# A change to a kernel

A Trainium2 kernel in raw Bass. Each change is traced through the code before it is run; then its result is given, and at the end why.

## The inputs

From the reference program:

~~~python
D_MODEL = 1024
BATCH = 1
SEQ = 512
DEPTH = 2
DEC_BATCH = 1
DEC_SEQ = 32
PAST_LEN = 1024
CHUNK = 64
POOL_WINDOWS = (2, 4, 8, 16)
POOL_GROUPS = len(POOL_WINDOWS)
POOL_WIDTH = D_MODEL // 2
POOL_GD = POOL_WIDTH // POOL_GROUPS
POOL_BUF = max(POOL_WINDOWS) - 1
RET_HEADS = 4
RET_DK = D_MODEL // 8
RET_DV = D_MODEL // 8
RET_WIDTH = RET_HEADS * RET_DV
N_BRANCH = 2
IN_WIDTH = POOL_WIDTH + 4 * RET_WIDTH + N_BRANCH * D_MODEL
D_FF = ((8 * D_MODEL // 3 + 127) // 128) * 128
N_MOD = 9
ROPE_BASE = 10000.0
EPS = 1e-6
kernel_name = "hybrid_pool_retention_streaming_step"
F32 = jnp.float32
_drawn_inputs = setup_inputs
def setup_inputs(seed: int = 0) -> dict:
    key = jax.random.key(seed)
    ks = jax.random.split(key, 24)
    D = D_MODEL
    def nrm(k, shape, s):
        return jax.random.normal(k, shape, jnp.float32) * s
    return {
        "x_prompt": nrm(ks[0], (BATCH, SEQ, D), 1.0),
        "x_sample": nrm(ks[1], (DEC_BATCH, DEC_SEQ, D), 1.0),
        "c_prompt": nrm(ks[2], (BATCH, D), 1.0),
        "c_sample": nrm(ks[3], (DEC_BATCH, D), 1.0),
        "cache_pool": nrm(ks[4], (DEPTH, DEC_BATCH, POOL_BUF, POOL_WIDTH), 1.0),
        "state_ret": nrm(ks[5], (DEPTH, DEC_BATCH, RET_HEADS, RET_DK, RET_DV), 0.3),
        "w_ada": nrm(ks[6], (DEPTH, D, N_MOD * D), 0.5 * D ** -0.5),
        "b_ada": nrm(ks[7], (DEPTH, N_MOD * D), 0.01),
        "norm_g": 1.0 + nrm(ks[8], (DEPTH, 3, D), 0.1),
        "w_up1": nrm(ks[9], (DEPTH, D, 2 * D_FF), D ** -0.5),
        "w_down1": nrm(ks[10], (DEPTH, D_FF, D), D_FF ** -0.5),
        "w_up2": nrm(ks[11], (DEPTH, D, 2 * D_FF), D ** -0.5),
        "w_down2": nrm(ks[12], (DEPTH, D_FF, D), D_FF ** -0.5),
        "w_in": nrm(ks[13], (DEPTH, D, IN_WIDTH), D ** -0.5),
        "pool_map": nrm(ks[14], (DEPTH, POOL_GROUPS, POOL_GD, POOL_GD), POOL_GD ** -0.5),
        "pool_scale": 1.0 + nrm(ks[15], (DEPTH, POOL_WIDTH), 0.1),
        "w_pool_out": nrm(ks[16], (DEPTH, POOL_WIDTH, D), POOL_WIDTH ** -0.5),
        "ret_gn": 1.0 + nrm(ks[17], (DEPTH, RET_WIDTH), 0.1),
        "w_ret_out": nrm(ks[18], (DEPTH, RET_WIDTH, D), RET_WIDTH ** -0.5),
        "w_o": nrm(ks[19], (DEPTH, D, D), D ** -0.5),
        "final_g": 1.0 + nrm(ks[20], (D,), 0.1),
    }
def setup_inputs(seed=0):
    import zlib
    import numpy as np
    out = dict(_drawn_inputs(seed))
    spreads = {}
    factors = {'ret_gn': 3.525}
    for name, (base, spread) in spreads.items():
        noise = np.random.default_rng([zlib.crc32(name.encode()), seed]).standard_normal(out[name].shape)
        drawn = base * np.exp(spread * noise) if base else spread * noise
        out[name] = __import__('jax').numpy.asarray(drawn.astype(out[name].dtype))
    for name, factor in factors.items():
        out[name] = (out[name] * factor).astype(out[name].dtype)
    return out
~~~

## The kernel

This version passes the check below. Parts that the changes do not touch are left out, as marked.

~~~python
from contextlib import ExitStack
import numpy as np
import concourse.bass as bass
from concourse import mybir
ALU = mybir.AluOpType
ACT = mybir.ActivationFunctionType
F32 = mybir.dt.float32
F32R = mybir.dt.float32r
P = 128
D = 1024
TP, TS = 512, 32
T = TP + TS
HT = T // 2
KD = D // P
DEPTH = 2
FF = 2816
HK = FF // P // 2
# ... lines 18 to 26 left out
CHUNKS = 6
# ... lines 28 to 34 left out
K_ID, K_ONE, K_EPS, K_COS, K_SIN = 0, 128, 256, 258, 258 + T
# ... lines 36 to 41 left out
K_ALL = K_INV + GROUPS * 16
RING = 3
DIRECT = 16
# ... lines 45 to 53 left out
    if step_[0] in ("qk", "v", "pool", "map", "g"):
        SLOTS[step_] = len(SLOTS) % 2
def moved(layer, stage):
# ... lines 57 to 63 stand in the diff
    def at(self, more=0):
        return self.n + more
    def step(self, k=1):
        self.n += k
def halves(ap):
    return ap.rearrange("p (h t) -> p h t", h=2)
def trunk_kernel(nc, x_prompt, x_sample, c_prompt, c_sample, cache_pool, state_ret, w_ada, b_ada,
# ... lines 71 to 74 left out
    with ctx:
        def sb(name, shape, dt=F32, stack=ctx):
            return stack.enter_context(nc.sbuf_tensor(name, [P, *shape], dt))
        def sem(name):
            return ctx.enter_context(nc.semaphore(name))
        x = sb("x", [KD, T])
        h_hi, h_lo = sb("h_hi", [KD, T], F32R), sb("h_lo", [KD, T], F32R)
        raw = [sb(f"raw{p}", [SLOT]) for p in range(2)]
        w_hi = [sb(f"w_hi{p}", [SLOT], F32R) for p in range(2)]
# ... lines 84 to 89 stand in the diff
        c_by = sb("c_by", [KD, 2])
        mod_s = sb("mod_s", [24, 2])
        coef = sb("coef", [SETS, 3, KD, 2])
# ... lines 93 to 96 left out
        acted = sb("acted", [2, 2, HT])
        prod = sb("prod", [2, 2, HT])
        with ExitStack() as st:
            rows_in = sb("rows_in", [DEPTH, 2, P], stack=st)
            x_in = sb("x_in", [TOK, D], stack=st)
            y_out = sb("y_out", [2, D], stack=st)
            mod_row = sb("mod_row", [4, 512], stack=st)
            c_rows = sb("c_rows", [P], stack=st)
            more_raw = [sb(f"more_raw{n}", [2, 512], stack=st) for n in range(FIRST_RING - RING)]
        with ExitStack() as st:
# ... lines 107 to 112 stand in the diff
                k = sb("k", [HEADS, T], stack=st2)
                v = sb("v", [TOK, HEADS * DK], stack=st2)
                yp_hi, yp_lo = sb("yp_hi", [GROUPS, T], F32R, st2), sb("yp_lo", [GROUPS, T], F32R, st2)
                with ExitStack() as st3:
# ... lines 117 to 120 left out
                    first = sb("first", [16], stack=st3)
# ... lines 122 to 126 left out
            ry_hi, ry_lo = sb("ry_hi", [HEADS, T], F32R, st), sb("ry_lo", [HEADS, T], F32R, st)
        acc = ctx.enter_context(nc.psum_tensor("acc", [P, 4, 512], F32))
        ps_mod = ctx.enter_context(nc.psum_tensor("ps_mod", [P, 512], F32))
        ps_misc = ctx.enter_context(nc.psum_tensor("ps_misc", [P, 512], F32))
        ps_sum = ctx.enter_context(nc.psum_tensor("ps_sum", [P, 2, 512], F32))
        ident = const[:, K_ID:K_ID + P]
        cos, sin = const[:, K_COS:K_COS + T], const[:, K_SIN:K_SIN + T]
        eps = const[:, K_EPS:K_EPS + 1]
# ... lines 135 to 143 left out
        c_landed = sem("c_landed")
        c_turned = sem("c_turned")
# ... lines 146 to 153 stand in the diff
        rows_copied = sem("rows_copied")
        c_ok = sem("c_ok")
# ... lines 156 to 197 left out
        def mod_cols(s, j=0, n=24):
            return ps_mod[:, 48 * s + 2 * j:48 * s + 2 * (j + n)].rearrange("p (j g) -> p j g", g=2)
# ... lines 200 to 214 left out
        def tallies(count):
            return [Tally() for _ in range(count)]
        @block.sync
        def _(sp):
            unit, = tallies(1)
            for n, t in enumerate((c_prompt, c_sample)):
                sp.dma_start(c_rows[n * KD:(n + 1) * KD, :], t.rearrange("a (k f) -> (a k) f", f=P)).then_inc(c_landed, 16)
            def load(p, first_part, second_part):
                if unit.n >= 2:
                    sp.wait_ge(w_split, unit.at(-1))
# ... lines 225 to 240 left out
            def ffn(layer, w_up, w_down, begun=0):
                for half in range(2):
                    for n in range(HK):
                        if half or n >= begun:
                            up((half + n) % 2, w_up, layer, half * HK + n)
                    for n in range(KD):
                        rows((half + 1 + n) % 2, w_down, layer, half * HK, HK, n * P, P)
            def direct(n):
                if n >= FIRST_RING:
                    sp.wait_ge(ada_used, n - FIRST_RING + 1)
                sp.dma_start(first_raw[n % FIRST_RING][:, :, :], ada_source(0, n // 4, n % 4))\
                    .then_inc(ada_first[n % FIRST_RING], 16)
            def layer_loads(layer):
# ... lines 254 to 292 left out
                ffn(layer, w_up2, w_down2)
            for layer in range(DEPTH):
# ... lines 295 to 304 left out
        def _(pool):
            rounded, squared, added = tallies(3)
            def odd_h(q):
                kk, half = q % KD, q // KD
                own = slice(half * HT, (half + 1) * HT)
                rounded.step(2)
                pool.wait_ge(h_rounded, rounded.at())
                pool.tensor_tensor(h_lo[:, kk, own], scaled_x(q), h_hi[:, kk, own].bitcast(F32), ALU.subtract)\
                    .then_inc(h_ready[1], 1)
            def add_squares(first):
                squared.step(2)
                for n in range(1, KD - 1):
                    pool.wait_ge(x_squared, squared.at(n - 1))
                    if n >= 2:
                        pool.wait_ge(sq_added, added.at())
                    pool.tensor_tensor(sq_sum, square_of(0) if n == 1 else sq_sum, square_of(n), ALU.add)\
                        .then_inc(sq_added, 1)
                    added.step()
                squared.step(KD - 2 if first else KD - 1)
            def turn(first=False, last=False):
                add_squares(first)
                if not last:
                    for q in range(1, 2 * KD, 2):
                        odd_h(q)
            def window_sums(g, layer):
                pool.wait_ge(tails_ok, layer * 2 + (g // 2 + 1))
# ... lines 331 to 333 left out
                for n in range(g + 1):
                    if n:
                        pool.wait_ge(doubled, layer * 10 + (g * (g + 1) // 2 + n))
                    dst = win[n % 2]
# ... lines 338 to 352 stand in the diff
                turn()
                for g in range(GROUPS):
                    window_sums(g, layer)
                turn()
                bring(layer, 2)
# ... lines 358 to 365 stand in the diff
                pe.wait_ge(w_split, unit.at(1))
                unit.step()
# ... lines 368 to 372 left out
            def product(out, ws, xs, nk, ready=None):
                for kk in range(nk):
                    if ready is not None and kk in (0, nk - 1):
                        pe.wait_ge(u_ready, ready + (2 * kk if kk else 2 * nk - 4))
                    for n, (a, b) in enumerate(((0, 0), (0, 1), (1, 0))):
                        last = mm(out, ws(a, kk), xs(b, kk), start=(kk == 0 and n == 0),
# ... lines 379 to 386 left out
            def unit_half(p, hf, bank, follow=False, second=False):
                w = w_view(p, "p (b k n) -> p b k n", SLOT, b=2, k=KD)
                take(bank)
                if follow:
                    for kk in range(KD):
# ... lines 392 to 395 left out
                        for b in range(2):
                            for n, (c, d) in enumerate(((0, 0), (0, 1), (1, 0))):
                                last = mm(acc[:, 2 * bank + b, 0:HT], w[c][:, b, kk, :],
# ... lines 399 to 408 left out
            def block_unit(p, place=None):
                begin_unit()
                w = w_view(p, "p (b k n) -> p b k n", SLOT, b=2, k=KD)
                for hf in range(2):
# ... lines 413 to 415 left out
                                       parts(h_hi, h_lo, hf), KD)
                    done(hf, last)
# ... lines 418 to 435 stand in the diff
                if c == 2:
                    pe.wait_ge(row_copied, 1)
                for kp in range(4):
                    n = 4 * c + kp
                    pe.wait_ge(ada_first[n % FIRST_RING], 16 * (n // FIRST_RING + 1))
                    for e in range(2):
                        last = mm(first_bank(c)[0:2, :], c_by[:, 2 * kp + e, :], first_raw[n % FIRST_RING][:, e, :],
                                  start=(kp == 0 and e == 0), stop=(kp == 3 and e == 1))
                    last.then_inc(ada_used, 1)
            def turn_rows():
                pe.wait_ge(row_copied, DIRECT // 4)
                for j in range(DIRECT):
# ... lines 448 to 454 stand in the diff
                    added.step(KD - 2)
                    pe.wait_ge(sq_added, added.at())
                    squares.step(KD - 1)
                else:
                    squares.step()
                    pe.wait_ge(x_squared, squares.at())
                for hf in hfs:
                    last = mm(ps_sum[:, hf, 0:HT], const[:, K_ONE:K_ONE + P], src[:, cols(hf)],
                              start=(part == 0), stop=(part == 1))
                    if part == 1:
# ... lines 465 to 467 left out
            pe.matmul(ps_mod[:, 0:2 * KD], c_rows[0:2 * KD, :], ident[0:2 * KD, 0:2 * KD], is_transpose=True,
# ... lines 469 to 471 left out
            for kk in range(KD):
                p = kk % 2
                take(p)
                for b in range(JB):
                    pe.matmul(acc[:, 2 * p, b * P:(b + 1) * P], x_in[:, b, kk * P:(kk + 1) * P], ident,
                              is_transpose=True, start=True, stop=True)
                done(p, pe.matmul(acc[:, 2 * p + 1, 0:TS], x_in[0:TS, JB, kk * P:(kk + 1) * P], ident[0:TS, 0:TS],
                                  is_transpose=True, start=True, stop=True))
            pe.wait_ge(rows_landed, 16 * 6 * DEPTH)
            for layer in range(DEPTH):
                pe.matmul(ps_sum[:, 1, layer * 192:layer * 192 + R_ALL], rows_in[0:R_ALL, layer, 0, :],
                          ident[0:R_ALL, 0:R_ALL], is_transpose=True, start=True, stop=True)
                n = R_CACHE
                last = pe.matmul(ps_sum[:, 1, layer * 192 + R_ALL:layer * 192 + R_ALL + n], rows_in[0:n, layer, 1, :],
                                 ident[0:n, 0:n], is_transpose=True, start=True, stop=True)
# ... lines 487 to 489 left out
            def ffn(todo):
                for half in range(2):
                    place = half * (2 * HK + KD) - 4
                    for n in range(HK):
                        if half == 0 and n == 0:
                            begin_unit()
                            unit_half(0, 0, 0, follow=True)
                            pe.wait_ge(second_begun, seconds.at(1))
                            seconds.step()
                            unit_half(1, 0, 1, second=True)
                            unit_half(0, 1, 0, follow=True)
                            unit_half(1, 1, 1)
                        elif half or n > 1:
                            block_unit((half + n) % 2, (todo, place + 2 * n))
                    place += 2 * HK
                    u_first = u_t.at(1)
                    u_t.step(2 * HK)
                    for n in range(KD):
                        begin_unit()
                        w = w_view((half + 1 + n) % 2, "p (k n) -> p k n", HK * P, k=HK)
                        take(n % 2)
                        for hf in range(2):
                            last = product(acc[:, 2 * (n % 2) + hf, 0:HT], lambda a, kk: w[a][:, kk, :],
                                           parts(u_hi, u_lo, hf), HK,
                                           u_first + hf if n == 0 else None)
                            if half and n == KD - 1 and hf == 0:
                                done(1, last)
                                column_sum(0, 0, 1)
                                column_sum(1, 0)
                        done(n % 2, last)
                        mods(todo, place + n)
            def head(hd):
                own = slice(hd * DK, (hd + 1) * DK)
                take(0)
                pe.wait_ge(acc_free[1], pair1.at(0))
                for b in range(JB):
                    pe.matmul(acc[:, 0, b * P:(b + 1) * P], k[:, hd, b * P:(b + 1) * P], ident,
                              is_transpose=True, start=True, stop=True)
# ... lines 528 to 532 left out
                def values(b):
                    mask_t.step()
                    pe.wait_ge(masked_ok, mask_t.at())
                    pe.matmul(ps_sum[:, 0, b * P:TP], v[:, b, own], masked[:, b % 2, 0:TP - b * P],
                              start=(b == 0), stop=(b == JB - 1))
                if hd == 0:
                    layers.step()
                    pe.wait_ge(s_landed, layers.at() * 16)
                scores(0)
                if hd < 2:
                    tails.step()
                    pe.wait_ge(tails_ok, tails.at())
                scores(1)
                pe.wait_ge(y_copied, y_t.at(1))
# ... lines 547 to 555 left out
                pe.wait_ge(masked_ok, mask_t.at())
# ... lines 557 to 560 left out
                pe.wait_ge(acc_free[0], pair0.at(1))
# ... lines 562 to 565 left out
            def group_sum():
                gn_t.step()
                pe.wait_ge(gn_split, gn_t.at())
# ... lines 569 to 574 left out
            def middle():
                for kind, n in MID:
# ... lines 577 to 584 left out
                    if kind == "pool":
                        pe.wait_ge(acc_free[1], pair1.at(1))
# ... lines 587 to 602 left out
                    elif kind == "map":
                        begin_unit()
                        w = w_view(slot, "p (g n) -> p g n", 2 * P, g=2)
                        for e in range(2):
                            g = 2 * n + e
                            yp_t.step()
                            pe.wait_ge(yp_ready, yp_t.at())
# ... lines 610 to 619 left out
                for mh in range(2):
                    def gate_out(i):
                        block_unit(0)
                        pe.wait_ge(side_ready, side_t.at())
# ... lines 624 to 632 left out
                    side_t.step(8)
                    pe.wait_ge(side_ready, side_t.at(-2))
                    def outs(i):
                        for e in range(2):
                            begin_unit()
                            w = w_view(e, "p (k n) -> p k n", 4 * 256, k=4)
                            for b in range(2):
# ... lines 640 to 650 left out
                                for kk in range(4):
                                    if kk == 3:
                                        pe.wait_ge(side_ready, side_t.at())
                                    for hf in range(2):
                                        for n, (c, d) in enumerate(((0, 0), (0, 1), (1, 0))):
                                            last = mm(acc[:, 2 * b + hf, 0:HT], w[c][:, kk, b * P:(b + 1) * P],
                                                      (m_hi, m_lo)[d][:, kk, cols(hf)],
                                                      start=(kk == 0 and n == 0), stop=(kk == 3 and n == 2))
                                done(b, last)
# ... lines 660 to 665 stand in the diff
            column_sum(1, 0, 1)
            for layer in range(DEPTH):
# ... lines 668 to 670 left out
                ffn(moved(layer, 0))
                layers_begun[0] = 1
                middle()
                ffn(moved(layer, 2))
            column_sum(1, 1)
            for t in range(TOK):
                if t in (0, 2):
                    h0.step(KD)
                    pe.wait_ge(h_ready[0], h0.at())
# ... lines 680 to 684 left out
                for kk in range(KD):
                    last = pe.matmul(acc[0:rows, 2 * p + kk // 4, (kk % 4) * P:(kk % 4 + 1) * P],
                                     x[:, kk, t * P:t * P + rows], ident, is_transpose=True, start=True, stop=True)
# ... lines 688 to 694 stand in the diff
            for p in range(2):
                act.sem_inc(s_out[p], 32)
            for p in range(2):
                act.sem_inc(acc_free[p], 1)
            act.dma_start(const[:, 0:K_COS], consts[:, 0:K_COS]).then_inc(ident_in, 16)
# ... lines 700 to 703 left out
            def copy_row(c):
                act.wait_ge(ada_used, 4 * (c + 1))
                act.activation(mod_row[0:2, c, :], first_bank(c)[0:2, :], ACT.Copy).then_inc(row_copied, 1)
            def rest_of_const():
                act.dma_start(const[:, K_COS:K_ALL], consts[:, K_COS:K_ALL]).then_inc(const_in, 16)
            def split(p):
                act.wait_ge(raw_landed[p], lands[p].at(1) * 32)
                act.activation(w_hi[p][:, :], raw[p][:, :], ACT.Copy).then_inc(w_rounded, 1)
# ... lines 712 to 715 left out
            def square(n, x_new, a=0, b=T):
                act.wait_ge(*x_new)
                if n >= 2:
                    act.wait_ge(sq_added, added.at(max(n - 2, 1)))
                act.activation(square_of(n)[:, a:b], x[:, n, a:b], ACT.Square).then_inc(x_squared, 1)
                if n == KD - 1 and b == T:
                    added.step(KD - 2)
            def norm_root(hf):
                norms.step()
                act.wait_ge(sums_ready, norms.at())
                act.activation(rstd[:, hf * HT:(hf + 1) * HT], ps_sum[:, hf, 0:HT], ACT.Sqrt, scale=1.0 / D, bias=eps)\
                    .then_inc(root_ok, 1)
            def round_h(s, q):
                kk, half = q % KD, q // KD
                to = scaled_x(q)
                scale_t.step()
                act.wait_ge(scaled, scale_t.at())
# ... lines 733 to 735 left out
                if kk % 2:
                    for a, b, g in own_spans(half):
                        part = to[:, a - half * HT:b - half * HT]
                        last = act.activation(part, part, ACT.Identity, bias=coef[:, s, 0, kk, g:g + 1], scale=1.0)
                last.then_inc(h_rounded, 1)
            def last_square(hf):
                wait_group(1)
                square(KD - 1, (acc_free[1], pair1.at(1)), hf * HT, (hf + 1) * HT)
            def turn(s, first=False):
                if not first:
                    last_square(0)
                norm_root(0)
                if first:
                    norm_root(1)
                    split(0)
                    split(1)
                    copy_row(3)
                    rest_of_const()
                for q in (0, 1):
                    round_h(s, q)
                if not first:
                    last_square(1)
                for q in (2, 3, 4, 5, 6, 7):
                    round_h(s, q)
                    if q == 5 and s != 1 and not first:
                        split(1)
                if not first:
                    norm_root(1)
# ... lines 764 to 770 left out
            for layer in range(DEPTH):
                o = layer * 192
                act.activation(vec_t[:, layer * R_ALL:(layer + 1) * R_ALL], ps_sum[:, 1, o:o + R_ALL], ACT.Copy)\
                    .then_inc(rows_copied, 1)
                act.activation(cache_t[:, layer * R_CACHE:(layer + 1) * R_CACHE],
                               ps_sum[:, 1, o + R_ALL:o + R_ALL + R_CACHE], ACT.Copy).then_inc(rows_copied, 1)
            copy_row(1)
            copy_row(2)
            def down_steps(n, p, last_half):
# ... lines 780 to 790 stand in the diff
                                round_h(s, q)
                                if q == KD + 2:
                                    swish(0)
                            swish(1)
                            swish(0)
                            split(0)
                            swish(1)
                            continue
                        if half == 0 and n == 1:
                            continue
                        if n:
# ... lines 802 to 807 stand in the diff
                        if half and n == 0:
# ... lines 809 to 814 stand in the diff
                    for b in range(JB):
                        act.activation(kz[:, b, :], acc[:, 0, b * P:(b + 1) * P], ACT.Copy,
                                       scale=const[:, K_ZETA + hd * JB + b:K_ZETA + hd * JB + b + 1])
                    act.activation(kz[0:TS, JB, :], acc[0:TS, 1, 0:P], ACT.Copy,
                                   scale=const[0:TS, K_ZETAS + hd:K_ZETAS + hd + 1]).then_inc(acc_free[0], 1)
                    y_t.step()
                    act.wait_ge(y_ready, y_t.at())
                    act.activation(q[:, hd, 0:TP], ps_sum[:, 0, :], ACT.Copy)
                    act.activation(q[:, hd, TP:T], ps_sum[:, 1, 64:64 + TS], ACT.Copy).then_inc(y_copied, 1)
                    pairs[1].step()
                    act.wait_ge(acc_free[1], pair1.at(1))
# ... lines 826 to 829 left out
                for kind, n in MID:
                    if kind == "w":
                        split(n)
                    if kind in ("split", "mean"):
                        gn_t.step()
                    if kind == "qk":
                        if n >= 2:
                            act.wait_ge(gn_split, gn_t.at())
                        for hf in range(2):
                            wait_group(hf)
                            z = tmp[:, hf, :].rearrange("p (a t) -> p a t", a=2)
                            act.activation(z[64:128], acc[0:64, 2 * hf:2 * hf + 2, 0:HT], ACT.Copy)
                            act.activation(z[0:64], acc[64:128, 2 * hf:2 * hf + 2, 0:HT], ACT.Copy)\
                                .then_inc(swapped, 1)
                    elif kind == "v":
                        for t in range(TOK):
                            p, rows = (n * TOK + t) % 2, (P if t < JB else TS)
                            wait_group(p)
                            act.activation(v[0:rows, t, n * 256:(n + 1) * 256], acc[0:rows, 2 * p, 0:256], ACT.Copy)\
                                .then_inc(acc_free[p], 1)
                    elif kind == "pool":
                        pf_t.step()
                        act.wait_ge(halo_ready, pf_t.at())
# ... lines 853 to 861 left out
                        act.wait_ge(tails_t, pf_t.at())
# ... lines 863 to 866 left out
                        if n == 1:
                            act.wait_ge(tails_ok, pf_t.at())
# ... lines 869 to 879 left out
                    elif kind == "mean":
                        pairs[0].step()
                        act.wait_ge(acc_free[0], pair0.at(1))
# ... lines 883 to 887 left out
                    elif kind == "g":
                        for hf in range(2):
                            wait_group(hf)
                            if n:
                                act.wait_ge(gated, gated_t.at(1))
                                gated_t.step()
                            act.activation(acted[:, hf, :, :], pair_banks(hf), ACT.Silu).then_inc(acc_free[hf], 1)
                gated_t.step(2)
                act.wait_ge(gated, gated_t.at())
                for mh in range(2):
                    def gate_out(i):
                        for hf in range(2):
                            wait_group(hf)
                            act.activation(acted[:, hf, :, :], pair_banks(hf), ACT.Tanh, scale=0.5)\
# ... lines 902 to 910 left out
                    def outs(i):
                        for e in range(2):
# ... lines 913 to 918 left out
                            if mh:
                                square(n + 1, (acc_free[1], pair1.at(1)))
                    for i in range(2):
                        outs(i)
            for layer in range(DEPTH):
                layer_of[0] = layer
# ... lines 925 to 931 stand in the diff
                for n in range(KD, 2 * KD):
                    round_h(1, n)
                    if n == KD + 3:
# ... lines 935 to 941 stand in the diff
            last_square(1)
            norm_root(1)
            for t in range(TOK):
# ... lines 945 to 948 left out
                act.activation(y_out[0:rows, p, :].rearrange("p (b n) -> p b n", b=2), acc[0:rows, 2 * p:2 * p + 2, :],
                               ACT.Copy).then_inc(out_copied, 1)
            act.wait_ge(tails_out, 32 * DEPTH + 32)
            for p in range(2):
                act.wait_ge(s_out[p], 64 * DEPTH + 32)
        @block.vector
        def _(dve):
            unit, ada, pair0, pair1, norms, h_t, odd_t, rounded_t, u_t, swap_t, tails, mask_t, sc_t, y_t, \
                gn_t, sq_t, sums_t, gated_t, steps, chunk = tallies(20)
            pairs = (pair0, pair1)
            def step(ins):
                ins.then_inc(dve_step, 1)
                steps.step()
# ... lines 962 to 967 left out
            def two_parts(hi, lo, src, done):
                step(dve.tensor_copy(hi, src))
                settled()
                dve.tensor_tensor(lo, src, f(hi), ALU.subtract).then_inc(done, 1)
            def freed(p):
                dve.wait_ge(acc_free[p], pairs[p].at(1))
            def split(p):
                dve.wait_ge(w_rounded, unit.at(1))
                dve.tensor_tensor(w_lo[p][:, :], raw[p][:, :], f(w_hi[p][:, :]), ALU.subtract).then_inc(w_split, 1)
                unit.step()
            def ada_rows(todo, place):
                n, kp = divmod(place, 4)
                if n >= len(todo):
                    return
# ... lines 982 to 988 stand in the diff
                    for g in range(2):
                        by = c_by[:, 2 * kp + e, g:g + 1]
                        if kp == 0 and e == 0:
# ... lines 992 to 997 left out
                        if e and g:
                            last.then_inc(ada_used, 1)
                        else:
                            step(last)
# ... lines 1002 to 1011 stand in the diff
                    step(dve.tensor_tensor(mod_s[:, j:j + n, g], mod_cols(s, j, n)[:, :, g],
                                           vec_t[:, layer * R_ALL + R_B + 24 * s + j:layer * R_ALL + R_B + 24 * s + j + n],
# ... lines 1014 to 1022 left out
                settled()
            def gate_of(s, layer):
                bias_of(s, layer, 2 * KD, KD)
# ... lines 1026 to 1032 stand in the diff
                else:
                    gate_of(s, layer)
            def reciprocal_root(hf):
                norms.step()
                dve.wait_ge(root_ok, norms.at())
                step(dve.reciprocal(rstd[:, cols(hf)], rstd[:, cols(hf)]))
                settled()
            def make_h(s, half, after=None):
# ... lines 1041 to 1050 left out
                for q in range(q0, q0 + KD, 2):
# ... lines 1052 to 1063 left out
                    for a, b, g in own_spans(half):
                        last = dve.scalar_tensor_tensor(h_lo[:, kk, a:b], scaled_x(q)[:, a - half * HT:b - half * HT],
                                                        coef[:, s, 0, kk, g:g + 1], f(h_hi[:, kk, a:b]),
                                                        ALU.add, ALU.subtract)
# ... lines 1068 to 1073 left out
            def half_x(hf, s):
                dve.wait_ge(acc_ready[1], pair1.at(1))
# ... lines 1076 to 1082 left out
            def split_second():
                dve.wait_ge(w_rounded, unit.at(1))
                n = SLOT // 2
                dve.tensor_tensor(w_lo[1][:, 0:n], raw[1][:, 0:n], f(w_hi[1][:, 0:n]), ALU.subtract)\
                    .then_inc(second_begun, 1)
                dve.tensor_tensor(w_lo[1][:, n:SLOT], raw[1][:, n:SLOT], f(w_hi[1][:, n:SLOT]), ALU.subtract)\
                    .then_inc(w_split, 1)
                unit.step()
            def turn(s, before=None):
                def second_half(q):
                    if before is not None and q == 0:
                        half_x(1, before)
                if before is not None:
                    half_x(0, before)
                reciprocal_root(0)
                if before is None:
                    reciprocal_root(1)
                    split(0)
                    split_second()
                    dve.wait_ge(rows_turned, 1)
                    shift_scale(0, 0)
                make_h(s, 0, second_half)
                if s != 1 and before is not None:
                    split_second()
                if before is not None:
                    reciprocal_root(1)
            def update_x(n, p, s):
# ... lines 1110 to 1112 left out
                    last = dve.scalar_tensor_tensor(x[:, n, c:c + b - a], acc[:, 2 * p + hf, a:b],
                                                    coef[:, s, 2, n, g:g + 1], x[:, n, c:c + b - a],
                                                    ALU.mult, ALU.add)
# ... lines 1116 to 1121 stand in the diff
            for kk in range(KD):
                p = kk % 2
# ... lines 1124 to 1127 left out
            ada.step(DIRECT)
            def ffn(s, todo, last_stage):
                def evict(n, hf, p):
                    u_t.step()
                    dve.wait_ge(acted_ok, u_t.at())
                    dve.tensor_tensor(prod[:, p, 0, :], acted[:, p, 0, :], acc[:, 2 * p + 1, 0:HT],
                                      ALU.mult).then_inc(acc_free[p], 1)
                    pairs[p].step()
                    freed(p)
                    two_parts(u_hi[:, n, cols(hf)], u_lo[:, n, cols(hf)], prod[:, p, 0, :], u_ready)
                def early(q):
                    if q == KD + 2:
                        evict(0, 0, 0)
                for half in range(2):
                    place = half * (2 * HK + KD) - 4
                    for n in range(HK):
                        if half == 0 and n == 0:
                            make_h(s, 1, early)
                            evict(1, 0, 1)
                            evict(0, 1, 0)
                            split(0)
                            evict(1, 1, 1)
                            continue
                        if half == 0 and n == 1:
                            continue
                        if n:
                            split((half + n + 1) % 2)
                        for hf in range(2):
                            evict(n, hf, hf)
                            due(todo, place + 2 * n + hf)
                    place += 2 * HK
                    split(half)
                    for n in range(KD - half):
                        update_x(n, n % 2, s)
                        if not (half == 1 and last_stage and n >= KD - 2):
                            split((half + 1 + n) % 2)
                        due(todo, place + n)
                due(todo, place + KD - 1)
# ... lines 1166 to 1172 stand in the diff
                w = WINDOWS[g]
                sums_t.step(g + 1)
                dve.wait_ge(doubled, sums_t.at())
                src, other = win[g % 2], win[(g + 1) % 2]
                step(dve.tensor_tensor(first[:, :], src[:, HALO:HALO + 16],
                                       const[:, K_INV + 16 * g:K_INV + 16 * g + 16], ALU.mult))
                for a, n, c in ((HALO, TP, 0), (S0, TS, TP)):
                    step(dve.scalar_tensor_tensor(other[:, c:c + n], src[:, a:a + n], 1.0 / w, pf[:, b, a:a + n],
                                                  ALU.mult, ALU.subtract))
                settled()
                step(dve.tensor_tensor(other[:, 0:16], first[:, :], pf[:, b, HALO:HALO + 16], ALU.subtract))
                settled()
                two_parts(yp_hi[:, g, :], yp_lo[:, g, :], other[:, 0:T], yp_ready)
            def head(hd, layer):
                for b in range(JB):
# ... lines 1188 to 1190 left out
                    dve.tensor_tensor(masked[:, b % 2, 0:n], const[:, K_MASK + hd * TP:K_MASK + hd * TP + n],
                                      (ps_mod, ps_misc)[b % 2][:, 0:n], ALU.mult).then_inc(masked_ok, 1)
                sc_t.step()
                dve.wait_ge(sc_ready, sc_t.at())
                dve.tensor_tensor(masked_s[0:TS, :], const[0:TS, K_MASK + hd * TP:K_MASK + hd * TP + TS],
                                  ps_sum[0:TS, 1, 0:TS], ALU.mult).then_inc(masked_ok, 1)
                dve.tensor_tensor(q_xi[:, :], q[:, hd, TP:T], const[:, K_XI + hd * TS:K_XI + (hd + 1) * TS],
                                  ALU.mult).then_inc(masked_ok, 1)
                pair0.step()
                dve.wait_ge(acc_ready[1], pair1.at(1))
                pair1.step()
                dve.wait_ge(s_out[hd % 2], layer * 64 + (32 * (hd // 2) + 32))
                dve.scalar_tensor_tensor(s_new[hd % 2][:, 1, :], s_old[:, hd, :], const[:, K_GBLK + hd:K_GBLK + hd + 1],
                                         acc[:, 3, 0:DK], ALU.mult, ALU.add)
                dve.tensor_copy(s_new[hd % 2][:, 0, :], acc[:, 2, 0:DK]).then_inc(acc_free[1], 1)
            def middle(layer):
                for kind, n in MID:
# ... lines 1208 to 1227 left out
                    elif kind == "pool":
                        if n:
                            tails.step()
                            dve.wait_ge(tails_t, tails.at())
# ... lines 1232 to 1248 left out
                    elif kind == "split":
                        y_t.step()
                        dve.wait_ge(y_copied, y_t.at(1))
                        two_parts(gn_hi[:, :], gn_lo[:, :], q[:, n, :], gn_split)
                    elif kind == "mean":
                        dve.wait_ge(acc_ready[0], pair0.at(1))
# ... lines 1255 to 1282 left out
                    elif kind == "ret":
                        dve.wait_ge(gated, gated_t.at())
# ... lines 1285 to 1362 left out
def kernel(**inputs):
# ... lines 1364 to 1367 left out
    for name in _INS:
        a = np.ascontiguousarray(inputs[name])
        arrays[f"in_{name}"] = a
        args.append(nc.dram_tensor(f"in_{name}", a.shape, mybir.dt.from_np(a.dtype), kind="ExternalInput").ap())
    arrays["in_consts"] = constants()
    args.append(nc.dram_tensor("in_consts", (P, K_ALL), F32, kind="ExternalInput").ap())
    for i, (shape, dtype) in enumerate(_OUTS):
        args.append(nc.dram_tensor(f"out_{i}", shape, mybir.dt.from_np(np.dtype(dtype)), kind="ExternalOutput").ap())
# ... lines 1376 to 1378 left out
~~~

## The check

Each version is built for the chip and then run in the instruction-level simulator with its race detector on. The run must end, and the outputs must be finite and agree with the reference within bounds. A version can fail by a data race, a semaphore race, a deadlock, NaN or inf, wrong values, a read of memory that it has not written, or a refusal by the build. The simulator fills memory that was never written with NaN and refuses most reads of bytes that still belong to an earlier tile. The race detector takes semaphore waits and drains, with what follows from them, as order. Queue order serves between TensorE's matmuls and transposes, except in the row-tile case below; on another engine it does not order a compute instruction's write after an earlier compute instruction's read, whatever the distance. It also counts as data races, when nothing orders them, two engines on one PSUM bank and 32-partition quadrant, reads included; two matmuls from different row tiles of one tiling mode into one bank and quadrant; and two Pool instructions in which different Q7 cores both read or both write the same 16 partitions, the cores being counted from each operand's start partition. A wait on an engine's compute instruction covers its earlier compute instructions. Most reads of SBUF or PSUM bytes last written under another tensor's name are refused, padding included.

## Change 1, to the kernel above

~~~diff
--- before.py
+++ after.py
@@ -57,7 +57,10 @@
     first, last = ((4, 16), (16, 24), (24, 36), (36, 36))[2 * layer + stage // 2]
     return tuple(divmod(c, 3 * CHUNKS) for c in range(first, last))
 PLACES = 4 * HK + 2 * KD
-LATE = 3
+ROUND_AT, SUM_AT, LINE_AT, TURN_AT, COEF_AT = (4, 6), (5, 7), 8, 9, 8
+def chunk_at(todo, place, offset):
+    n, behind = divmod(place - offset, 4)
+    return n if not behind and 0 <= n < len(todo) else None
 class Tally:
     def __init__(self, start=0):
         self.n = start
@@ -84,6 +87,7 @@
         w_lo = [sb(f"w_lo{p}", [SLOT], F32R) for p in range(2)]
         const = sb("const", [K_ALL])
         ones = sb("ones", [P], F32R)
+        pick = sb("pick", [2, 2], F32R)
         vec_t = sb("vec_t", [DEPTH * R_ALL])
         cache_t = sb("cache_t", [DEPTH * R_CACHE])
         c_silu = sb("c_silu", [2 * KD])
@@ -107,6 +111,7 @@
             u_hi, u_lo = sb("u_hi", [HK, T], F32R, st), sb("u_lo", [HK, T], F32R, st)
             ada_raw = [sb(f"ada_raw{n}", [2, 512], stack=st) for n in range(RING)]
             ada_acc = [sb(f"ada_acc{n}", [2, 512], stack=st) for n in range(2)]
+            ada_hi, ada_lo = sb("ada_hi", [512], F32R, st), sb("ada_lo", [512], F32R, st)
         with ExitStack() as st:
             q = sb("q", [HEADS, T], stack=st)
             with ExitStack() as st2:
@@ -146,8 +151,13 @@
         ada_landed = [sem(f"ada_landed{n}") for n in range(RING)]
         ada_used = sem("ada_used")
         mods_summed = sem("mods_summed")
+        ada_rounded = sem("ada_rounded")
+        ada_split = sem("ada_split")
+        line_summed = sem("line_summed")
+        line_copied = sem("line_copied")
         c_ready = sem("c_ready")
         ones_ok = sem("ones_ok")
+        pick_ok = sem("pick_ok")
         acc_ready = [sem(f"acc_ready{p}") for p in range(2)]
         acc_free = [sem(f"acc_free{p}") for p in range(2)]
         rows_t = sem("rows_t")
@@ -338,15 +348,26 @@
                     pool.tensor_tensor(dst[:, 2 * span - 1:PW], src[:, 2 * span - 1:PW], src[:, span - 1:PW - span],
                                        ALU.add).then_inc(doubled, 1)
                     src, span = dst[:, :], 2 * span
-            ada, = tallies(1)
+            ada, rows_ = tallies(2)
             ada.step(DIRECT)
+            def ada_low(n):
+                for g in range(2):
+                    rows_.step()
+                    pool.wait_ge(ada_rounded, rows_.at())
+                    pool.tensor_tensor(ada_lo[:, :], ada_acc[n % 2][:, g, :], ada_hi[:, :].bitcast(F32), ALU.subtract)\
+                        .then_inc(ada_split, 1)
             def bring(layer, stage):
-                for l, c in moved(layer, stage):
+                todo = moved(layer, stage)
+                for n, (l, c) in enumerate(todo):
                     for kp in range(4):
+                        if kp == 3 and n:
+                            ada_low(n - 1)
                         slot = ada.n % RING
                         pool.wait_ge(ada_used, ada.at(1 - RING))
                         pool.dma_start(ada_raw[slot][:, :, :], ada_source(l, c, kp)).then_inc(ada_landed[slot], 16)
                         ada.step()
+                if todo:
+                    ada_low(len(todo) - 1)
             turn(first=True)
             for layer in range(DEPTH):
                 bring(layer, 0)
@@ -358,8 +379,8 @@
                 turn(last=layer == DEPTH - 1)
         @block.tensor
         def _(pe):
-            unit, ada, pair0, pair1, squares, h0, h1, u_t, tails, yp_t, mask_t, y_t, gn_t, side_t, layers, \
-                seconds, added = tallies(17)
+            unit, pair0, pair1, squares, h0, h1, u_t, tails, yp_t, mask_t, y_t, gn_t, side_t, layers, \
+                seconds, added, sums, lines = tallies(18)
             pairs, hs = (pair0, pair1), (h0, h1)
             mm = pe.matmul
             def begin_unit():
@@ -418,18 +439,24 @@
                     if place is not None:
                         mods(place[0], place[1] + hf)
             def mods(todo, place):
-                n, behind = divmod(place - LATE - 3, 4)
-                if behind or not 0 <= n < len(todo):
-                    return
-                ada.step(4)
-                pe.wait_ge(ada_used, ada.at())
-                c = todo[n][1]
                 for g in range(2):
+                    if chunk_at(todo, place, SUM_AT[g]) is not None:
+                        sums.step()
+                        pe.wait_ge(ada_split, sums.at())
+                        for e, part in enumerate((ada_hi, ada_lo)):
+                            last = mm(ps_misc[0:2, :], pick[:, g, :], part[:, :], start=(g == 0 and e == 0),
+                                      stop=(g == 1 and e == 1))
+                        last.then_inc(line_summed, 1)
+                n = chunk_at(todo, place, TURN_AT)
+                if n is not None:
+                    c = todo[n][1]
+                    lines.step()
+                    pe.wait_ge(line_copied, lines.at())
                     for b in range(4):
-                        last = mm(mod_cols(c // CHUNKS, (c % CHUNKS) * 4 + b, 1)[:, 0, g:g + 1],
-                                  ada_acc[n % 2][:, g, b * P:(b + 1) * P], const[:, K_ONE:K_ONE + 1],
-                                  start=True, stop=True)
-                last.then_inc(mods_summed, 1)
+                        last = pe.matmul(mod_cols(c // CHUNKS, (c % CHUNKS) * 4 + b, 1)[:, 0, :],
+                                         acted[0:2, b // 2, 1, b % 2 * P:(b % 2 + 1) * P], ident[0:2, 0:2], is_transpose=True,
+                                         start=True, stop=True)
+                    last.then_inc(mods_summed, 1)
             def direct_rows(c):
                 if c == 0:
                     pe.wait_ge(c_ready, 1)
@@ -448,7 +475,6 @@
                     last = pe.matmul(mod_cols(0, j, 1)[:, 0, :], mod_row[0:2, j // 4, (j % 4) * P:(j % 4 + 1) * P],
                                      ident[0:2, 0:2], is_transpose=True, start=True, stop=True)
                 last.then_inc(rows_turned, 1)
-                ada.step(DIRECT)
             def column_sum(part, *hfs):
                 src = (sq_sum, square_of(KD - 1))[part]
                 if part == 0:
@@ -660,6 +686,7 @@
                     for i in range(2):
                         outs(i)
             pe.wait_ge(ones_ok, 1)
+            pe.wait_ge(pick_ok, 4)
             pe.wait_ge(rows_copied, 2 * DEPTH)
             pe.wait_ge(row_copied, 2)
             column_sum(0, 0, 1)
@@ -688,7 +715,7 @@
                 done(p, last)
         @block.scalar
         def _(act):
-            land0, land1, pair0, pair1, norms, added, scale_t, pf_t, y_t, gated_t, gn_t = tallies(11)
+            land0, land1, pair0, pair1, norms, added, scale_t, pf_t, y_t, gated_t, gn_t, chunks, lines, rounded = tallies(14)
             pairs, lands = (pair0, pair1), (land0, land1)
             act.sem_inc(y_copied, 1)
             act.sem_inc(tails_out, 32)
@@ -780,11 +807,28 @@
                 wait_group(p)
                 if last_half:
                     square(n, (acc_free[p], pairs[p].at(1)))
-            def ffn(s, last_stage):
+            def modulation(todo, place):
+                for g in range(2):
+                    n = chunk_at(todo, place, ROUND_AT[g])
+                    if n is not None:
+                        if g == 0:
+                            chunks.step()
+                            act.wait_ge(ada_used, DIRECT + 4 * chunks.at())
+                        rounded.step()
+                        if rounded.n >= 2:
+                            act.wait_ge(line_summed, rounded.at(-1))
+                        act.activation(ada_hi[:, :], ada_acc[n % 2][:, g, :], ACT.Copy).then_inc(ada_rounded, 1)
+                if chunk_at(todo, place, LINE_AT) is not None:
+                    lines.step()
+                    act.wait_ge(line_summed, 2 * lines.at())
+                    act.activation(acted[0:2, :, 1, 0:2 * P], ps_misc[0:2, :].rearrange("p (a n) -> p a n", a=2), ACT.Copy)\
+                        .then_inc(line_copied, 1)
+            def ffn(s, last_stage, todo):
                 def swish(p):
                     wait_group(p)
                     act.activation(acted[:, p, 0, :], acc[:, 2 * p, 0:HT], ACT.Silu).then_inc(acted_ok, 1)
                 for half in range(2):
+                    place = half * (2 * HK + KD) - 4
                     for n in range(HK):
                         if half == 0 and n == 0:
                             for q in range(KD, 2 * KD):
@@ -802,6 +846,8 @@
                             split((half + n + 1) % 2)
                         for hf in range(2):
                             swish(hf)
+                            modulation(todo, place + 2 * n + hf)
+                    place += 2 * HK
                     split(half)
                     for n in range(KD - half):
                         down_steps(n, n % 2, half == 1)
@@ -809,6 +855,8 @@
                             act.activation(rstd[:, 0:1], eps, ACT.Sqrt)
                         if not (half == 1 and last_stage and n >= KD - 2):
                             split((half + 1 + n) % 2)
+                        modulation(todo, place + n)
+                modulation(todo, place + KD - 1)
             def middle():
                 def head(hd):
                     wait_group(0)
@@ -925,7 +973,7 @@
                 if layer == 0:
                     act.wait_ge(ident_in, 16)
                 turn(0, layer == 0)
-                ffn(0, False)
+                ffn(0, False, moved(layer, 0))
                 if layer == 0:
                     act.wait_ge(const_in, 16)
                 turn(1)
@@ -935,7 +983,7 @@
                         split(1)
                 middle()
                 turn(2)
-                ffn(2, layer == DEPTH - 1)
+                ffn(2, layer == DEPTH - 1, moved(layer, 2))
                 act.wait_ge(tails_out, layer * 32 + 64)
             last_square(0)
             norm_root(0)
@@ -982,7 +1030,7 @@
                 slot, to = ada.n % RING, ada_acc[n % 2]
                 dve.wait_ge(ada_landed[slot], 16 * (ada.n // RING + 1 - (DIRECT - slot + RING - 1) // RING))
                 if kp == 0 and chunk.n >= 2:
-                    dve.wait_ge(mods_summed, chunk.at(-1))
+                    dve.wait_ge(ada_split, 2 * chunk.at(-1))
                 if kp:
                     dve.wait_ge(ada_used, ada.n)
                 for e in range(2):
@@ -1002,10 +1050,10 @@
                 ada.step()
                 if kp == 3:
                     chunk.step()
-                    filled(*todo[n])
-            def filled(layer, c):
+                    filled(*todo[n], place)
+            def filled(layer, c, place):
                 if c % CHUNKS in (3, 5):
-                    sets_due.append((layer, c // CHUNKS, c % CHUNKS, chunk.n))
+                    sets_due.append((layer, c // CHUNKS, c % CHUNKS, chunk.n, place + COEF_AT))
             sets_due = []
             def bias_of(s, layer, j, n):
                 for g in range(2):
@@ -1026,7 +1074,7 @@
                 step(dve.tensor_scalar(coef[:, s, 2, :, :], mod_s[:, 2 * KD:, :], 0.5, None, ALU.mult))
                 settled()
             def coefficients():
-                layer, s, c, chunks = sets_due.pop(0)
+                layer, s, c, chunks, _ = sets_due.pop(0)
                 dve.wait_ge(mods_summed, chunks)
                 if c == 3:
                     shift_scale(s, layer)
@@ -1116,6 +1164,10 @@
                 last.then_inc(acc_free[p], 1)
             dve.wait_ge(ident_in, 16)
             dve.tensor_copy(ones[:, :], const[:, K_ONE:K_ONE + P]).then_inc(ones_ok, 1)
+            for g in range(2):
+                for a in range(2):
+                    one_or_zero = K_ONE if a == g else K_EPS + 1
+                    dve.tensor_copy(pick[:, g, a:a + 1], const[:, one_or_zero:one_or_zero + 1]).then_inc(pick_ok, 1)
             dve.wait_ge(c_ok, 1)
             dve.tensor_copy(c_by[:, :, :], c_silu[:, :].rearrange("p (g k) -> p k g", g=2)).then_inc(c_ready, 1)
             dve.wait_ge(c_ready, 1)
@@ -1166,7 +1218,7 @@
                 while sets_due:
                     coefficients()
             def due(todo, place):
-                if sets_due and place % 4 == 3:
+                if sets_due and place >= sets_due[0][4]:
                     coefficients()
                 ada_rows(todo, place)
             def window_means(g, b):
~~~

### Trace

1. The hunks in diff order.
 - Constants: `LATE` goes. `ROUND_AT=(4,6)`, `SUM_AT=(5,7)`, `LINE_AT=8`, `TURN_AT=9`, `COEF_AT=8` and `chunk_at` arrive.
 - SBUF: `pick` [2,2] F32R; `ada_hi`, `ada_lo` [512] F32R, in the stack with `ada_acc`.
 - Semaphores: `ada_rounded`, `ada_split`, `line_summed`, `line_copied`, `pick_ok`.
 - Pool: `ada_low` writes `ada_lo`; `bring` calls it before the kp=3 load of the next chunk and once at the end.
 - PE: `mods` sums through `pick` into `ps_misc[0:2,:]`, then transposes `acted[0:2,..,1,..]` into `ps_mod`; the `ada` tally goes; a `pick_ok` wait is added.
 - ACT: `modulation` writes `ada_hi`, then copies `ps_misc` to `acted[0:2,:,1,0:256]`; `ffn` receives `todo`.
 - DVE: `ada_acc` reuse waits on `ada_split`; `sets_due` carries a place; `pick` is written; `due` compares places.

2. Operands and first writes. `acted` is `[2, 2, HT]` with HT=272, so 256 columns fit. The line copy sees `ps_misc[0:2, :]` as (2,256), and PE reads `b // 2` and `b % 2 * P` from the same layout. `pick[:, g, :]` is 128 partitions by 2 columns, giving a [2,512] output, exactly one bank. `pick` gets four one-column copies from `const`, each incrementing `pick_ok`, and PE waits for 4. Columns 128, 129 onward and 257 lie below `K_COS`, which DVE covers with `ident_in`. Whether column `K_EPS + 1` is zero is in `constants()`, which is left out. Pool reads SBUF only. These operands raise no fault.

3. `ada_hi` and `ada_lo` reuse. Can ACT overwrite `ada_hi` under Pool or PE? Round r waits `line_summed >= r-1`. That increment rides on the matmuls that read both halves, and PE waited `ada_split` before them. Pool writes `ada_lo` for r only after `ada_rounded >= r`, which follows the same wait. Both buffers are safe.

4. `ada_acc` reuse. DVE starts chunk n with `ada_split >= 2*(n-1)`. For n=2 that is 2, so both rows of chunk 0 have been subtracted; ACT's reads precede those subtractions through `ada_rounded`. ACT's read waits `ada_used >= DIRECT + 4*(n+1)` on row 0. This is ordered.

5. Does Pool's placement lock up? Before the kp=3 load of chunk n comes `ada_low(n-1)`. It needs round (n-1,1), at ACT place 4n+2, which needs sum (n-1,0) at PE place 4n+1. DVE wants the kp=3 load only at place 4n+3. For n=1 the places are 6, 5 and 7. The last chunk of the longest list (12 chunks) turns at 44+9=53, and the last place is 48+7=55. No cycle appears.

6. `ps_mod`: can the turn of chunk n+1 (place 4n+13) meet DVE's `coefficients` read for chunk n (place 4n+3+8=4n+11)? The turn waits `line_copied`, from ACT at place 4n+12. There round (n+2,0) comes first and waits `ada_used` through chunk n+2. Its last increment comes from `ada_rows` at place 4n+11, issued on DVE after `coefficients()`. Hence the read is covered. For the last sets, chunk 15 is the end of the first list, so no later turn follows in that list.

7. `acted` slot 1: could line n+1 overwrite what turn n still reads? Line n+1 waits `line_summed >= 2*(n+2)`, whose last increment is sum (n+1,1) at place 4n+11, after turn n at 4n+9 on PE. MATMULs complete in program order by the Trainium skill's TensorE page, so this closes.

8. `ps_misc` reuse is next. Writer: sum (n,g) at place 4n+5 or 4n+7. Reader: the ACT line copy at 4n+8. Next writer: sum (n+1,0) at 4n+9, with `start=True`. Take n=0 in the first ffn. Place 8 is half 0, unit 6, hf 0, since -4+12=8.
 - ACT at place 8, in order: g=0 has `chunk_at(todo, 8, 4)` = 1, so round 3 waits `line_summed >= 2` and issues `ada_hi` with `ada_rounded` to 3. Only afterwards, `LINE_AT` gives chunk 0: wait `line_summed >= 2`, then copy `ps_misc[0:2, :]`, incrementing `line_copied` to 1.
 - Pool: `ada_low(1)` row 0 waits `ada_rounded >= 3` and raises `ada_split` to 3. It needs nothing of the line copy.
 - PE at place 9: `chunk_at(todo, 9, 5)` = 1, `sums` goes to 3, `pe.wait_ge(ada_split, sums.at())` passes at 3, and the matmul writes `ps_misc[0:2, :]`. The wait `pe.wait_ge(line_copied, lines.at())` stands in the turn block below it, after this write.

9. Does another wait on PE carry the copy? Between places 8 and 9 stands unit 6, hf 1. Its bank release is `acc_free[1]` from unit 5's eviction, which depends on ACT's swish of place 7, before the line copy. The `w_split` for unit 6 comes from DVE work on the preceding unit. The lines inside `block_unit` that are left out fall between `for hf` and the product arguments; nothing printed there names `line_copied`.

10. Can Pool's other waits carry it? Before `ada_low(1)`, loads of chunk 2 wait for `ada_used` up to DIRECT+8, which is DVE place 7. That too precedes ACT's copy at place 8. The wait on `ada_rounded` covers ACT's earlier instructions only, and the line copy is the later one. The gap is therefore open.

11. Is the gap serious? The copy reads partitions 0-1 of the `ps_misc` bank, and the matmul writes those same bytes. The Trainium skill's PSUM page says a TensorE write and a ScalarE read in one bank and quadrant must be kept apart by a semaphore. In time the copy probably finishes while Pool subtracts, so the values could survive, but the detector asks for order, and there is none. The pattern repeats at 4n+9 for every consecutive pair of chunks, so it does not depend on a rare place.

12. Weighing: the `ada_hi`, `ada_acc`, `acted` and `ps_mod` chains close, and no deadlock is seen. The zero column in `const` and the SBUF total cannot be settled from the printed lines. The first certain fault is at place 9 of the first ffn: the sum of chunk 1 row 0 overwrites `ps_misc` without order against ACT's copy of chunk 0's line. The forecast is a data race reported on `ps_misc`.

Verdict before the run: it fails with a data race (chance of passing: 7 in 100).

### Result

The version failed with a data race.

~~~text
PsumBankConflict: PSUM bank conflict (core 0): PE WRITE(ps_misc) and the earlier Activation READ(ps_misc) both use PSUM bank 5, partitions 0-31, and nothing orders them: the earlier instruction is Activation instruction #90 and engine PE is only synchronized with Activation instructions through #89.
Prior Instruction I-21145 : ACT Activation wait:S[line_summed]>=2 out=[dt.float32@acted_set+272:[[1088, 2], [544, 2], [1, 256]]] in=[dt.float32@ps_misc_set:[[512, 2], [1, 512]], 0, 1, 0] func=ActivationFunctionType.Copy  update:S[line_copied]++1
Current Instruction I-2271 :  PE Matmult wait:S[ada_split]>=3 out=[dt.float32@ps_misc_set:[[512, 2], [1, 512]]] in=[dt.float32r@ada_hi_set:[[512, 128], [1, 512]], dt.float32r@pick_set:[[4, 128], [1, 2]]] start_tensor_calc=True stop_tensor_calc=False tile_size=(128, 32) tile_position=(0, 0) 
~~~

## Trying a fix

Steps 8 to 10 found it. Activation instruction #90 is the chunk 0 line copy of step 8, waiting `line_summed` >= 2; PE's I-2271, waiting `ada_split` >= 3, is the chunk 1 sum, ordered only through Activation #89. The existing `line_copied` wait must precede it, so the turn block moves above the sums.

~~~diff
--- before.py
+++ after.py
@@ -440,12 +440,4 @@
                         mods(place[0], place[1] + hf)
             def mods(todo, place):
-                for g in range(2):
-                    if chunk_at(todo, place, SUM_AT[g]) is not None:
-                        sums.step()
-                        pe.wait_ge(ada_split, sums.at())
-                        for e, part in enumerate((ada_hi, ada_lo)):
-                            last = mm(ps_misc[0:2, :], pick[:, g, :], part[:, :], start=(g == 0 and e == 0),
-                                      stop=(g == 1 and e == 1))
-                        last.then_inc(line_summed, 1)
                 n = chunk_at(todo, place, TURN_AT)
                 if n is not None:
@@ -458,4 +450,12 @@
                                          start=True, stop=True)
                     last.then_inc(mods_summed, 1)
+                for g in range(2):
+                    if chunk_at(todo, place, SUM_AT[g]) is not None:
+                        sums.step()
+                        pe.wait_ge(ada_split, sums.at())
+                        for e, part in enumerate((ada_hi, ada_lo)):
+                            last = mm(ps_misc[0:2, :], pick[:, g, :], part[:, :], start=(g == 0 and e == 0),
+                                      stop=(g == 1 and e == 1))
+                        last.then_inc(line_summed, 1)
             def direct_rows(c):
                 if c == 0:
~~~

At place 4n+9 PE now waits `line_copied` >= n+1 before the sum of chunk n+1 writes `ps_misc`. The copy needs only `line_summed` 2n+2, raised at place 4n+7, so no cycle arises, and no count or space changes. The last turn covers the last line before `middle`. What remains is a fault the race hid, in the stacked buffers `ada_hi` and `ada_lo` or in the left-out lines; a pass is likely. Chance of passing: 84 in 100.

The patched version deadlocked.

~~~text
DeadlockException: Deadlock detected!
simulate(): machine quiescent with 26 timeline(s) still parked — deadlock:
  core 0 I-194: parked on SemWait { wait: SyncWait { sync_type: semaphore, id: 107, ant_name: Some("w_split"), wait_mode: sem_ge_imm, wait_value: Some(35), wait_reg: None }, receive_overhead_ns: 0 }
  core 0 I-21348: parked on SemWait { wait: SyncWait { sync_type: semaphore, id: 140, ant_name: Some("sq_added"), wait_mode: sem_ge_imm, wait_value: Some(7), wait_reg: None }, receive_overhead_ns: 8 }
  core 0 I-21350: parked on DeviceAcquire { device: Engine { engine: Activation, component: WAIT_STAGE }, role: OTHER, parts: DeviceParts { mask: 65535, mode: 0 } }
  core 0 I-21352: parked on DeviceAcquire { device: Engine { engine: Activation, component: WAIT_STAGE }, role: OTHER, parts: DeviceParts { mask: 65535, mode: 0 } }
[cut]
~~~

### A second try, on top of the first

The first fault is gone; a deadlock that it hid now shows, one that step 5 missed. I-21348, likely ACT's, waits for `sq_added` >= 7: after six adds in the first turn, that is `square(2)` in the second half of the first ffn, place 50. `down_steps` stands before `modulation`, so round (11,1), due at 44+6=50 by `ROUND_AT`, is behind it. Pool ends `bring` with `ada_low(11)`, which waits for `ada_rounded` >= 24, and only afterwards makes that add in `add_squares`. `w_split` 35 is the split after place 50's step. The message is cut. The round must precede `square(2)`: `ROUND_AT` (4, 5) puts it at 49, where `square(1)` has no such wait. The third list also has 12 chunks and is mended too; the 8-chunk list ended at 34.

~~~diff
--- before.py
+++ after.py
@@ -58,5 +58,5 @@
     return tuple(divmod(c, 3 * CHUNKS) for c in range(first, last))
 PLACES = 4 * HK + 2 * KD
-ROUND_AT, SUM_AT, LINE_AT, TURN_AT, COEF_AT = (4, 6), (5, 7), 8, 9, 8
+ROUND_AT, SUM_AT, LINE_AT, TURN_AT, COEF_AT = (4, 5), (5, 7), 8, 9, 8
 def chunk_at(todo, place, offset):
     n, behind = divmod(place - offset, 4)
~~~

Round (11,1) at ACT place 49 waits for sum (11,0) at PE place 49, which needs round (11,0) at place 48 and nothing later on ACT, so Pool reaches its adds before `square(2)`. Counts and the order of rounds stay, hence the buffer arguments too. At each 4n+5 ACT now waits for PE's same place; the turn there needs only the line copy at 4n+4. Later stages have not run to the end yet, so a further hidden fault is possible. Chance of passing: 82 in 100.

The patched version passed the check.

The run confirms both edits together on this check, not on a chip. Both cure real faults and keep the change; each row-1 rounding now gives up one place of slack and waits for PE's same place. `ROUND_AT` alone was not run. The first try's "a fault the race hid, in the stacked buffers `ada_hi` and `ada_lo` or in the left-out lines" missed: the hidden deadlock stood in printed lines.

## Why change 1 failed

The first rule is the checker's bank rule: two engines on one PSUM bank and quadrant need an order. The PSUM page states the same hazard. Before the change `mods` wrote its results straight into `ps_mod` and used no `ps_misc`, so no copy had to precede a later chunk's sum.

The second rule is that an engine's queue must not stand at a wait whose release needs an instruction further down that queue, through however many other engines. Before the change `bring` only issued loads, released by `ada_used`, so Pool reached its adds without a rounding from ACT.

On a chip the first order is equally missing, and by the PSUM page an overlap corrupts the read and raises an error. Pool's subtraction lies between the rounding and the matmul, so the copy may often finish in time; not run.

The trace in hindsight. The forecast was right. Steps 8 to 10 decided the race, and they hold.

Step 5 is false: "No cycle appears." It followed places between ACT, PE and DVE, but left out the work that Pool owes after `bring`: the adds in `turn()`, for which `square` waits inside `down_steps`. The first try's run deadlocked there. Step 12's "no deadlock is seen" fails with it.

The zero in column 257 and the space total rested on left-out lines. That the first version built settles the space; the patched version keeps these copies, and its agreement with the reference speaks for the zero.

To carry over. When a pipelined step reuses one PSUM bank for the next chunk, check that a wait ahead of the overwriting matmul covers the previous chunk's evacuation, directly or through other engines; where both fall in the same call, a wait placed after the matmul does not. Also follow each helper's in-order queue through every list and into the work after it, for a wait whose release needs a later instruction of that helper.
